# A change to a kernel

A Trainium2 kernel in Tile for eight cores. Each change is traced through the code before it is run; then its result is given, and at the end why.

## The inputs

From the reference program:

~~~python
D_MODEL = 1024
BATCH = 1
SEQ = 512
DEPTH = 1
D_MIX = D_MODEL
D_A = D_MIX // 2
A_GROUPS = 4
A_DH = D_A // A_GROUPS
A_CHUNK = 128
D_B = D_MIX - D_A
B_HEADS = 8
B_DH = D_B // B_HEADS
B_BLOCK = 256
B_TOPK = 3
B_QCHUNK = 64
D_IN_PROJ = 2 * D_A + 3 * D_B
D_PLE = 256
N_GROUPS = 4
EXP_PER_GROUP = 8
N_EXPERTS = N_GROUPS * EXP_PER_GROUP
D_FF_EXP = 256
TOP_K_EXP = 2
MOE_TCHUNK = 2048
EPS = 1e-6
NEG = -1e30
kernel_name = "hymba_gmlp_moba_hiermoe_block"
_drawn_inputs = setup_float32
def setup_float32(seed: int = 0) -> dict:
    key = jax.random.key(0)
    ks = jax.random.split(key, 24)
    f = jnp.float32
    nrm = lambda k, shape, s: jax.random.normal(k, shape, f) * s
    gain = lambda k, shape: 1.0 + 0.05 * jax.random.normal(k, shape, f)
    L = DEPTH
    return {
        "x": jax.random.normal(ks[0], (BATCH, SEQ, D_MODEL), f),
        "p": jax.random.normal(ks[1], (DEPTH, BATCH, SEQ, D_PLE), f),
        "g_mix": gain(ks[2], (L, D_MODEL)),
        "w_in": nrm(ks[3], (L, D_MODEL, D_IN_PROJ), D_MODEL ** -0.5),
        "g_v_a": gain(ks[4], (L, D_A)),
        "w_s": nrm(ks[5], (L, A_GROUPS, A_CHUNK, A_CHUNK), A_CHUNK ** -0.5),
        "b_s": 1.0 + 0.1 * jax.random.normal(ks[6], (L, A_GROUPS, A_CHUNK), f),
        "g_q": gain(ks[7], (L, B_DH)),
        "g_k": gain(ks[8], (L, B_DH)),
        "g_out_a": gain(ks[9], (L, D_A)),
        "g_out_b": gain(ks[10], (L, D_B)),
        "w_out": nrm(ks[11], (L, D_MIX, D_MODEL), D_MIX ** -0.5),
        "g_ffn": gain(ks[12], (L, D_MODEL)),
        "w_group": nrm(ks[13], (L, D_MODEL, N_GROUPS), D_MODEL ** -0.5),
        "w_expert": nrm(ks[14], (L, D_MODEL, N_EXPERTS), D_MODEL ** -0.5),
        "w_gate_e": nrm(ks[15], (L, N_EXPERTS, D_MODEL, D_FF_EXP), D_MODEL ** -0.5),
        "w_up_e": nrm(ks[16], (L, N_EXPERTS, D_MODEL, D_FF_EXP), D_MODEL ** -0.5),
        "w_down_e": nrm(ks[17], (L, N_EXPERTS, D_FF_EXP, D_MODEL), D_FF_EXP ** -0.5),
        "g_ple": gain(ks[18], (L, D_MODEL)),
        "w_ple": nrm(ks[19], (L, D_PLE, D_MODEL), D_PLE ** -0.5),
        "w_ple_gate": nrm(ks[20], (L, D_MODEL, D_MODEL), D_MODEL ** -0.5),
    }
def setup_float32(seed=0):
    import zlib
    import numpy as np
    out = dict(_drawn_inputs(seed))
    spreads = {}
    factors = {'g_ple': 8.0}
    for name, (base, spread) in spreads.items():
        noise = np.random.default_rng([zlib.crc32(name.encode()), seed]).standard_normal(out[name].shape)
        drawn = base * np.exp(spread * noise) if base else spread * noise
        out[name] = __import__('jax').numpy.asarray(drawn.astype(out[name].dtype))
    for name, factor in factors.items():
        out[name] = (out[name] * factor).astype(out[name].dtype)
    return out
def setup_inputs():
    return {k: jnp.asarray(v).astype(jnp.bfloat16) for k, v in setup_float32(0).items()}
~~~

## The kernel

This version passes the check below. Parts that the changes do not touch are left out, as marked.

~~~python
import concourse.bass as bass
from concourse import mybir
from concourse.masks import make_identity
# ... lines 4 to 9 stand in the diff
ALL = ("core_a", "core_b", "hbm")
GRP = ("core_a", "core_b")
RG = [list(range(8))]
EPS = 1e-6
NEG = -1e30
def input_shard_spec():
    return {
        "p": (None, None, ALL, None),
# ... lines 18 to 26 stand in the diff
    V, A, G, T, S = nc.vector, nc.scalar, nc.gpsimd, nc.tensor, nc.sync
# ... lines 28 to 34 stand in the diff
            if tag is None:
                return sb.tile(shape, dt, name=name)
            return sb.tile(shape, dt, name=name, tag=tag, bufs=bufs)
# ... lines 38 to 44 stand in the diff
                T.matmul(wmb[:], lhsT=ones[:], rhs=ones[:].unsqueeze(1).to_broadcast([128, 4, 128]), start=True, stop=True)
        ones = st([128, 128], BF, "ones")
        V.memset(ones[:], 1.0)
        g_raw = st([8, 128], BF, "g_raw")
        A.dma_start(out=g_raw[:], in_=ins["g_mix"][0].rearrange("(k p) -> k p", p=128))
        x_sb = st([128, 4, 1024], BF, "x_sb", "x8")
        xv = ins["x"][0].rearrange("(n p) d -> p n d", p=128)
        for j in range(4):
            S.dma_start(out=x_sb[:, j], in_=xv[:, j])
        w = st([128, 8, 384], BF, "w")
        W = ins["w_in"][0].rearrange("(k p) c -> p k c", p=128)
        own = pid * 64
        S.dma_start(out=w[:, :, 0:64], in_=W[:, :, bass.ds(own, 64)])
        S.dma_start(out=w[:, :, 64:192], in_=W[:, :, bass.ds(512 + (pid // 2) * 128, 128)])
        for i in range(3):
            S.dma_start(out=w[:, :, 192 + i * 64:256 + i * 64], in_=W[:, :, bass.ds(1024 + 512 * i + own, 64)])
        idn = st([128, 128], BF, "idn")
        make_identity(nc, idn[:])
        r_raw = st([32, 128], BF, "r_raw")
        V.memset(r_raw[:], 0.0)
        ws_raw = st([128, 128], BF, "ws_raw")
        gv_b = st([128, 64], BF, "gv_b")
        G.dma_start(out=r_raw[24:25, 0:64], in_=ins["g_q"][0:1])
        G.dma_start(out=r_raw[25:26, 0:64], in_=ins["g_k"][0:1])
        G.dma_start(out=r_raw[26:27], in_=ins["b_s"][0])
        G.dma_start(out=ws_raw[:], in_=ins["w_s"][0, 0])
        G.dma_start(out=gv_b[:], in_=ins["g_v_a"][0:1].to_broadcast([128, 64]))
        cmask = st([128, 128], BF, "cmask")
        V.memset(cmask[:], 0.0)
        G.affine_select(out=cmask[:], in_=cmask[:], compare_op=ALU.is_ge, fill=NEG, base=0,
                        pattern=[[-1, 128]], channel_multiplier=1)
        G.dma_start(out=r_raw[0:8], in_=ins["g_ffn"][0].rearrange("(k p) -> k p", p=128))
        G.dma_start(out=r_raw[8:16], in_=ins["g_ple"][0].rearrange("(k p) -> k p", p=128))
        G.dma_start(out=r_raw[16:24, 0:64], in_=ins["g_out_a"][0].rearrange("(k p) -> k p", p=64))
        G.dma_start(out=r_raw[16:24, 64:128], in_=ins["g_out_b"][0].rearrange("(k p) -> k p", p=64))
        epst = st([128, 1], F32, "epst")
        V.memset(epst[:], EPS)
        hones = st([128, 128], BF, "hones")
        V.memset(hones[:], 0.0)
        V.memset(hones[0:64, 0:64], 1.0)
        V.memset(hones[64:128, 64:128], 1.0)
# ... lines 86 to 93 stand in the diff
        S.dma_start(out=xo_raw[:], in_=ins["x"][0, bass.ds(own, 64)])
        wo = st([128, 8, 1024], BF, "wo")
        S.dma_start(out=wo[0:64], in_=ins["w_out"][0, 0:512].rearrange("(r p) d -> p r d", p=64))
        S.dma_start(out=wo[64:128], in_=ins["w_out"][0, 512:1024].rearrange("(r p) d -> p r d", p=64))
        wr = st([128, 8, 36], BF, "wr")
        S.dma_start(out=wr[:, :, 0:32], in_=ins["w_expert"][0].rearrange("(k p) e -> p k e", p=128))
        S.dma_start(out=wr[:, :, 32:36], in_=ins["w_group"][0].rearrange("(k p) e -> p k e", p=128))
        p_sb = st([64, 256], BF, "p_sb")
        S.dma_start(out=p_sb[:], in_=ins["p"][0, 0])
        wp = st([128, 2, 1024], BF, "wp")
        S.dma_start(out=wp[:], in_=ins["w_ple"][0].rearrange("(k p) d -> p k d", p=128))
        wg = st([128, 4, 8, 256], BF, "wg")
        wu = st([128, 4, 8, 256], BF, "wu")
        wd = st([128, 4, 2, 1024], BF, "wd")
        wpg = st([128, 8, 1024], BF, "wpg")
        slots = {"g": (wg, "w_gate_e"), "u": (wu, "w_up_e"), "d": (wd, "w_down_e")}
        def load_w(names, gate=None):
            for nm in names.split():
                if nm[0] == "p":
                    h = int(nm[1])
                    dst = wpg[:, 4 * h:4 * h + 4]
                    src = ins["w_ple_gate"][0, 512 * h:512 * h + 512].rearrange("(k p) d -> p k d", p=128)
# ... lines 116 to 122 stand in the diff
        load_w("g0 u0 d0 g1 u1")
        A.preload_act_table_set("natural_log_exp_and_others")
        warm(5)
        t = pt("gt")
        T.transpose(t[:, 0:8], g_raw[:], idn[0:8, 0:8])
        gmx = st([128, 8], F32, "gmx")
        V.tensor_copy(gmx[:], t[:, 0:8])
        xT = st([128, 8, 512], BF, "xT", "xT8")
        junk = st([128, 1024], BF, "junk", "junk")
        ssx = st([128, 4], F32, "ssx")
        for j in range(4):
            t = pt("xt")
            for k in range(8):
                T.transpose(t[:, k * 128:(k + 1) * 128], x_sb[:, j, k * 128:(k + 1) * 128], idn[:])
            V.tensor_tensor(xT[:, :, j * 128:(j + 1) * 128], t[:].rearrange("p (k q) -> p k q", k=8),
                            gmx[:].unsqueeze(2).to_broadcast([128, 8, 128]), op=ALU.mult)
            A.activation(junk[:], x_sb[:, j], AF.Square, accum_out=ssx[:, j:j + 1])
            warm(1)
        rsx = st([128, 4], F32, "rsx")
        lnx = st([128, 4], F32, "lnx")
        A.activation(lnx[:], ssx[:], AF.Ln, bias=epst[:, 0:1], scale=1.0 / 1024)
        A.activation(rsx[:], lnx[:], AF.Exp, scale=-0.5)
        A.preload_act_table(AF.Gelu_apprx_tanh)
        ga = st([128, 4, 192], BF, "ga")
        qkv = st([128, 4, 3, 64], BF, "qkv")
        for i in range(4):
            a = pm("pa")
            for k in range(8):
                T.matmul(a[:, 0:192], lhsT=xT[:, k, i * 128:(i + 1) * 128], rhs=w[:, k, 0:192], start=k == 0, stop=k == 7)
            A.activation(ga[:, i], a[:, 0:192], AF.Gelu_apprx_tanh, scale=rsx[:, i:i + 1])
        A.preload_act_table_set("natural_log_exp_and_others")
        ssqk = st([128, 4, 2], F32, "ssqk")
        sqk = st([128, 4, 128], BF, "sqk")
        for i in range(4):
            a = pm("pb")
            for k in range(8):
                T.matmul(a[:, 0:192], lhsT=xT[:, k, i * 128:(i + 1) * 128], rhs=w[:, k, 192:384], start=k == 0, stop=k == 7)
            A.activation(sqk[:, i], a[:, 0:128], AF.Square, scale=rsx[:, i:i + 1])
            V.reduce_sum(ssqk[:, i], sqk[:, i].rearrange("p (a b) -> p a b", a=2), axis=AX)
            V.tensor_scalar(qkv[:, i].rearrange("p a b -> p (a b)"), a[:, 0:192], rsx[:, i:i + 1], None, op0=ALU.mult)
        lnq = st([128, 8], F32, "lnq")
        rsqk = st([128, 4, 2], F32, "rsqk")
        A.activation(lnq[:], ssqk[:].rearrange("p i a -> p (i a)"), AF.Ln, bias=epst[:, 0:1], scale=1.0 / 64)
        A.activation(rsqk[:].rearrange("p i a -> p (i a)"), lnq[:], AF.Exp, scale=-0.5)
        qn = st([128, 4, 2, 64], BF, "qn")
        V.tensor_tensor(qn[:], qkv[:, :, 0:2], rsqk[:].unsqueeze(3).to_broadcast([128, 4, 2, 64]), op=ALU.mult)
        t = pt("gt2")
        T.transpose(t[:, 0:32], r_raw[:], idn[0:32, 0:32])
        gT = st([128, 32], F32, "gT")
        V.tensor_copy(gT[:], t[:, 0:32])
        gqk = st([64, 1], F32, "gqk")
        V.scalar_tensor_tensor(out=gqk[:], in0=gT[0:64, 24:25], scalar=0.125, in1=gT[0:64, 25:26], op0=ALU.mult, op1=ALU.mult)
        wst = st([128, 128], BF, "wst")
        G.affine_select(out=ws_raw[:], in_=ws_raw[:], compare_op=ALU.is_ge, fill=0.0, base=0,
                        pattern=[[-1, 128]], channel_multiplier=1)
        t = pt("wt")
        T.transpose(t[:, 0:128], ws_raw[:], idn[:])
        V.tensor_copy(wst[:], t[:, 0:128])
        gav = ga[:, :, 64:192]
        sqv = st([128, 4, 128], BF, "sqv")
        V.tensor_tensor(sqv[:], gav, gav, op=ALU.mult)
        ssv = st([128, 4], F32, "ssv")
        V.reduce_sum(ssv[:], sqv[:], axis=AX)
        rsv = st([128, 4], F32, "rsv")
        lnv = st([128, 4], F32, "lnv")
        A.activation(lnv[:], ssv[:], AF.Ln, bias=epst[:, 0:1], scale=1.0 / 128)
        A.activation(rsv[:], lnv[:], AF.Exp, scale=-0.5)
        warm(4)
        tk = pt("tk")
        tq = pt("tq")
        for a, tt in ((1, tk), (0, tq)):
            for i in range(4):
                T.transpose(tt[0:64, i * 128:(i + 1) * 128], qn[:, i, a], idn[:])
        qT = st([64, 512], BF, "qT")
        kT = st([64, 512], BF, "kT")
        A.activation(kT[:], tk[0:64, 0:512], AF.Copy)
        V.tensor_scalar(qT[:], tq[0:64, 0:512], gqk[:, 0:1], None, op0=ALU.mult)
        warm(2)
        nmx = st([128, 4], F32, "nmx")
        rsum = st([128, 4], F32, "rsum")
# ... lines 203 to 205 left out
        for i in (3, 2, 1, 0):
            n = (i + 1) * 128
            s = sc[i] = pm("sc")
            T.matmul(s[:, 0:n], lhsT=qT[:, i * 128:n], rhs=kT[:, 0:n], start=True, stop=False)
            T.matmul(s[:, i * 128:n], lhsT=idn[:], rhs=cmask[:], start=False, stop=True)
            V.tensor_reduce(nmx[:, i:i + 1], s[:, 0:n], axis=AX, op=ALU.max, negate=True)
            pr[i] = st([128, n], BF, "pr%d" % i)
            A.activation(pr[i][:], s[:, 0:n], AF.Exp, bias=nmx[:, i:i + 1], accum_out=rsum[:, i:i + 1])
            V.reciprocal(rinv[:, i:i + 1], rsum[:, i:i + 1])
            V.tensor_scalar(pr[i][:], pr[i][:], rinv[:, i:i + 1], None, op0=ALU.mult)
        vn = st([128, 4, 64], BF, "vn")
        for i in range(4):
            V.scalar_tensor_tensor(out=vn[:, i], in0=ga[:, i, bass.ds(64 + vhalf, 64)], scalar=rsv[:, i:i + 1], in1=gv_b[:], op0=ALU.mult, op1=ALU.mult)
        mx = pm("mx")
        T.matmul(mx[:, 0:256], lhsT=wst[:], rhs=vn[:].rearrange("p i b -> p (i b)"), start=True, stop=True)
        ya = st([128, 4, 64], BF, "ya")
        V.scalar_tensor_tensor(out=ya[:], in0=mx[:, 0:256].rearrange("p (i b) -> p i b", i=4), scalar=gT[:, 26:27], in1=ga[:, :, 0:64], op0=ALU.add, op1=ALU.mult)
        warm(4)
        yT = st([128, 512], BF, "yT", "yT")
        o = pm("o")
# ... lines 226 to 229 left out
        def pv(i):
            for b in range(i + 1):
                T.matmul(o[64:128, i * 128:(i + 1) * 128], lhsT=qkv[:, b, 2], rhs=prT[i][:, b * 128:(b + 1) * 128], start=b == 0, stop=b == i)
        tp = pt("tp")
        for i in (3, 2):
            for b in range(i + 1):
                T.transpose(tp[:, (3 - i) * 512 + b * 128:(3 - i) * 512 + (b + 1) * 128], pr[i][:, b * 128:(b + 1) * 128], idn[:])
            n = (i + 1) * 128
            if i == 3:
                V.tensor_copy(prT3[:], tp[:, 0:n])
            else:
                A.activation(prT2[:], tp[:, 512:512 + n], AF.Copy)
        ty = pt("ty")
        for i in range(4):
            T.transpose(ty[0:64, i * 128:(i + 1) * 128], ya[:, i], idn[:])
        A.activation(yT[0:64], ty[0:64, 0:512], AF.Copy)
        pv(3)
        tp = pt("tp1")
        for i in (1, 0):
            for b in range(i + 1):
                T.transpose(tp[:, (1 - i) * 256 + b * 128:(1 - i) * 256 + (b + 1) * 128], pr[i][:, b * 128:(b + 1) * 128], idn[:])
        V.tensor_copy(prT10[:], tp[:, 0:384])
        pv(2)
        A.activation(yT[64:128, 256:512], o[64:128, 256:512], AF.Copy)
        pv(1)
        pv(0)
        V.tensor_copy(yT[64:128, 0:256], o[64:128, 0:256])
        yr = st([128, 8, 64], BF, "yr")
        with tc.collective(replica_groups=RG, shared_outs=[yr[:]], sems=1) as cc:
            (rv,) = cc.sems
            inc = cc.remote_dma_broadcast_einops(yr[:], yT[:], remote_sem=rv, rearrange="R p (S t) -> S p R t")
            cc.wait_inc(rv, inc, acquire=[yr[:]])
        def bk(g):
            return g.unsqueeze(2).to_broadcast([128, 8, 64])
        def bt(r):
            return r.unsqueeze(1).to_broadcast([128, 8, 64])
        def colsum_rsqrt(s, n, name):
            ln = st([128, 64], F32, name + "l")
            rs = st([128, 64], F32, name + "r")
            A.activation(ln[:], s[:, 0:64], AF.Ln, bias=epst[:, 0:1], scale=1.0 / n)
            A.activation(rs[:], ln[:], AF.Exp, scale=-0.5)
            return rs
        t = pt("xot")
        for k in range(8):
            T.transpose(t[:, k * 64:(k + 1) * 64], xo_raw[:, k * 128:(k + 1) * 128], idn[0:64, 0:64])
        xo = st([128, 8, 64], BF, "xo")
        V.tensor_copy(xo[:].rearrange("p k t -> p (k t)"), t[:, 0:512])
        tpp = pt("tpp")
        for k in range(2):
            T.transpose(tpp[:, k * 64:(k + 1) * 64], p_sb[:, k * 128:(k + 1) * 128], idn[0:64, 0:64])
        pTs = st([128, 2, 64], BF, "pTs")
        V.tensor_copy(pTs[:].rearrange("p k t -> p (k t)"), tpp[:, 0:128])
        pp = pm("pp")
        for m in range(8):
            for k in range(2):
                T.matmul(pp[:, m * 64:(m + 1) * 64], lhsT=wp[:, k, m * 128:(m + 1) * 128], rhs=pTs[:, k], start=k == 0, stop=k == 1)
        ple = st([128, 8, 64], BF, "ple")
        A.activation(ple[:].rearrange("p m t -> p (m t)"), pp[:], AF.Copy)
        wrf = st([128, 8, 36], F32, "wrf")
        V.tensor_tensor(wrf[:], wr[:], gT[:, 0:8].unsqueeze(2).to_broadcast([128, 8, 36]), op=ALU.mult)
        warm(6)
        ysq = st([128, 8, 64], BF, "ysq", "sq")
        V.tensor_tensor(ysq[:], yr[:], yr[:], op=ALU.mult)
        s = pm("cs")
        for k in range(8):
            T.matmul(s[:, 0:64], lhsT=hones[:], rhs=ysq[:, k], start=k == 0, stop=k == 7)
        rsy = colsum_rsqrt(s, 512, "rsy")
        yg = st([128, 8, 64], F32, "yg")
        V.tensor_tensor(yg[:], yr[:], bk(gT[:, 16:24]), op=ALU.mult)
        yn = st([128, 8, 64], BF, "yn")
        V.tensor_tensor(yn[:], yg[:], bt(rsy[:]), op=ALU.mult)
        load_w("d1 g2 u2 d2", yr[0:1, 0, 0:1])
        warm(5)
        h = st([128, 8, 64], F32, "h")
        hg = st([128, 8, 64], BF, "hg")
        hsq = st([128, 8, 64], BF, "hsq", "sq")
        ph = [pm("pha"), pm("phb")]
        for hh in range(2):
            m4 = slice(4 * hh, 4 * hh + 4)
            for m in range(4):
                for r in range(8):
                    T.matmul(ph[hh][:, m * 64:(m + 1) * 64], lhsT=wo[:, r, (4 * hh + m) * 128:(4 * hh + m + 1) * 128], rhs=yn[:, r], start=r == 0, stop=r == 7)
            V.tensor_tensor(h[:, m4], ph[hh][:, 0:256].rearrange("p (m t) -> p m t", m=4), xo[:, m4], op=ALU.add)
# ... lines 313 to 320 stand in the diff
                T.transpose(th[0:64, (k % 4) * 128:(k % 4 + 1) * 128], hg[:, k], idn[:])
            if hh:
                V.tensor_copy(snd[:, 512:1024], th[0:64, 0:512])
            else:
                A.activation(snd[:, 0:512], th[0:64, 0:512], AF.Copy)
        for k in range(8):
            T.matmul(pl[0:64, 0:36], lhsT=h[:, k], rhs=wrf[:, k], start=k == 0, stop=k == 7)
        for k in range(8):
            T.matmul(ph2[0:64, 0:1], lhsT=hsq[:, k], rhs=ones[:, 0:1], start=k == 0, stop=k == 7)
        hx = st([128, 4, 1024], BF, "hx", "x8")
        with tc.collective(replica_groups=RG, shared_outs=[hx[:]], sems=1) as cc:
            (rv,) = cc.sems
            inc = cc.remote_dma_broadcast_einops(hx[:], snd[:], remote_sem=rv, repeat="R (j p) f -> S (R p) j f", sizes={"j": 4})
            cc.wait_inc(rv, inc, acquire=[hx[:]])
        lnh = st([64, 1], F32, "lnh")
# ... lines 336 to 342 stand in the diff
        gm = st([64, 8], F32, "gm")
        gi = st([64, 8], U32, "gi")
        V.max(gm[:], lg[:, 32:40])
        ngm = st([64, 1], F32, "ngm")
        V.tensor_scalar(ngm[:], gm[:, 0:1], -1.0, None, op0=ALU.mult)
        gex = st([64, 4], F32, "gex")
        gsum = st([64, 1], F32, "gsum")
        A.activation(gex[:], lg[:, 32:36], AF.Exp, bias=ngm[:, 0:1], accum_out=gsum[:])
        V.max_index(gi[:], gm[:], lg[:, 32:40])
        gif = st([64, 1], F32, "gif")
        V.tensor_copy(gif[:], gi[:, 0:1])
        pen = st([64, 4], F32, "pen")
        V.tensor_scalar(pen[:], iota32[:, 0:4], gif[:, 0:1], NEG, op0=ALU.not_equal, op1=ALU.mult)
        em = st([64, 4, 8], F32, "em")
        V.tensor_tensor(em[:], lg[:, 0:32].rearrange("p (g e) -> p g e", g=4), pen[:].unsqueeze(2).to_broadcast([64, 4, 8]), op=ALU.add)
        e8 = st([64, 8], F32, "e8")
        ei = st([64, 8], U32, "ei")
        emf = em[:].rearrange("p g e -> p (g e)")
        V.max(e8[:], emf)
        dl = st([64, 1], F32, "dl")
        V.tensor_tensor(dl[:], e8[:, 1:2], e8[:, 0:1], op=ALU.subtract)
        ex = st([64, 1], F32, "ex")
        A.activation(ex[:], dl[:], AF.Exp)
        A.preload_act_table(AF.Silu)
        V.max_index(ei[:], e8[:], emf)
        eif = st([64, 2], F32, "eif")
        V.tensor_copy(eif[:], ei[:, 0:2])
        den = st([64, 1], F32, "den")
        V.scalar_tensor_tensor(out=den[:], in0=ex[:], scalar=1.0, in1=gsum[:], op0=ALU.add, op1=ALU.mult)
        cw = st([64, 2], F32, "cw")
        V.reciprocal(cw[:, 0:1], den[:])
        V.tensor_tensor(cw[:, 1:2], cw[:, 0:1], ex[:], op=ALU.mult)
        c1 = st([64, 32], F32, "c1")
        c2 = st([64, 32], F32, "c2")
        cmb = st([64, 33], BF, "cmb")
        V.tensor_copy(cmb[:, 32:33], rsh[:])
        V.tensor_scalar(c1[:], iota32[:], eif[:, 0:1], cw[:, 0:1], op0=ALU.is_equal, op1=ALU.mult)
        V.tensor_scalar(c2[:], iota32[:], eif[:, 1:2], cw[:, 1:2], op0=ALU.is_equal, op1=ALU.mult)
        V.tensor_tensor(cmb[:, 0:32], c1[:], c2[:], op=ALU.add)
        cx = st([128, 4, 33], BF, "cx")
        with tc.collective(replica_groups=RG, shared_outs=[cx[:]], sems=1) as cc:
            (rv,) = cc.sems
            inc = cc.remote_dma_broadcast_einops(cx[:], cmb[:], remote_sem=rv, repeat="R (j p) f -> S (R p) j f", sizes={"j": 4})
            cc.wait_inc(rv, inc, acquire=[cx[:]])
        load_w("g3 u3 d3 p0 p1", cx[0:1, 0, 0:1])
# ... lines 388 to 508 stand in the diff
        recs = [rec[:, a:a + n].rearrange("p m t2 t -> p (m t2 t)").rearrange("p (R f) -> p R f", R=8) for a, n in pieces]
        mo = st([128, 8, 512], BF, "mo", "mo", 1)
        mos = [mo[:, a:a + n].rearrange("p m f -> p (m f)").rearrange("p (S m t) -> p S m t", S=8, m=n) for a, n in pieces]
        with tc.collective(replica_groups=RG, shared_outs=[r for r in recs], sems=3) as cc:
            incs = []
# ... lines 514 to 521 stand in the diff
                cc.wait_inc(cc.sems[i], incs[i], acquire=[recs[i]])
# ... lines 523 to 533 stand in the diff
            V.tensor_tensor(h2[:, mm], pr2[:, 0:n * 64].rearrange("p (m t) -> p m t", m=n), h[:, mm], op=ALU.add)
            A.activation(qsq[:, mm], h2[:, mm], AF.Square)
            V.tensor_tensor(hp[:, mm], h2[:, mm], gT[:, 8 + a:8 + a + n].unsqueeze(2).to_broadcast([128, n, 64]), op=ALU.mult)
            for k in range(a, a + n):
                T.matmul(s[:, 0:64], lhsT=ones[:], rhs=qsq[:, k], start=k == 0, stop=k == 7)
            if i == 1:
                continue
            k0, k1 = (0, 4) if i == 0 else (4, 8)
            for m in range(8):
                for k in range(k0, k1):
                    T.matmul(pg[i // 2][:, m * 64:(m + 1) * 64], lhsT=wpg[:, k, m * 128:(m + 1) * 128], rhs=hp[:, k], start=k == k0, stop=k == k1 - 1)
        rsp = colsum_rsqrt(s, 1024, "rsp")
        A.preload_act_table(AF.Sigmoid)
        zl = st([128, 8, 64], F32, "zl")
        V.tensor_copy(zl[:].rearrange("p m t -> p (m t)"), pg[0][:])
        z = st([128, 8, 64], F32, "z")
        sg = st([128, 8, 64], BF, "sg")
        oT = st([128, 8, 64], BF, "oT")
        fin = [st([64, 512], BF, "fin%d" % i) for i in range(2)]
        fxt = st([128, 2, 4, 512], BF, "fxt", "x8")
        fx = [fxt[:, 0], fxt[:, 1]]
        ov = outs[0][0].rearrange("(P j) d -> P j d", j=4)
        with tc.collective(replica_groups=RG, shared_outs=fx, sems=2) as cc:
            incs = []
            for hh in range(2):
                m4 = slice(4 * hh, 4 * hh + 4)
                rb = rsp[:].unsqueeze(1).to_broadcast([128, 4, 64])
                V.tensor_tensor(z[:, m4], pg[1][:, 256 * hh:256 * hh + 256].rearrange("p (m t) -> p m t", m=4), zl[:, m4], op=ALU.add)
                V.tensor_tensor(z[:, m4], z[:, m4], rb, op=ALU.mult)
                A.activation(sg[:, m4], z[:, m4], AF.Sigmoid)
                V.tensor_tensor(sg[:, m4], sg[:, m4], ple[:, m4], op=ALU.mult)
                V.tensor_tensor(oT[:, m4].rearrange("p m (j q) -> p m q j", j=4), sg[:, m4].rearrange("p m (q j) -> p m q j", j=4), h2[:, m4].rearrange("p m (q j) -> p m q j", j=4), op=ALU.add)
                to = pt("to")
                for m in range(4):
                    T.transpose(to[0:64, m * 128:(m + 1) * 128], oT[:, 4 * hh + m], idn[:])
                if hh:
                    A.activation(fin[hh][:], to[0:64, 0:512], AF.Copy)
                else:
                    V.tensor_copy(fin[hh][:], to[0:64, 0:512])
                incs.append(cc.remote_dma_broadcast_einops(fx[hh], fin[hh][:], remote_sem=cc.sems[hh], repeat="R (j p) f -> S (R p) j f", sizes={"j": 4}))
            for hh in range(2):
                cc.wait_inc(cc.sems[hh], incs[hh], acquire=[fx[hh]])
        for hh in range(2):
            (S if hh else A).dma_start(out=ov[:, :, 512 * hh:512 * hh + 512], in_=fx[hh])
~~~

## The check

Each version is built for the chip and then run in the instruction-level simulator with its race detector on. The run must end, and the outputs must be finite and agree with the reference within bounds. A version can fail by a data race, a semaphore race, a deadlock, NaN or inf, wrong values, a read of memory that it has not written, or a refusal by the build. The simulator fills memory that was never written with NaN and refuses most reads of bytes that still belong to an earlier tile. Tile gives a tile its slot at its first write; tiles of one tag take their slots in the order in which the code first writes them, while other ready work may be reordered; a deadlock over slots is found when the kernel is built.

## Change 1, to the kernel above

~~~diff
--- before.py
+++ after.py
@@ -4,6 +4,7 @@
 BF = mybir.dt.bfloat16
 F32 = mybir.dt.float32
 U32 = mybir.dt.uint32
+I32 = mybir.dt.int32
 AF = mybir.ActivationFunctionType
 ALU = mybir.AluOpType
 AX = mybir.AxisListType.X
@@ -18,9 +19,6 @@
         "g_v_a": (None, ALL),
         "w_s": (None, GRP, None, None),
         "b_s": (None, GRP, None),
-        "w_gate_e": (None, ALL, None, None),
-        "w_up_e": (None, ALL, None, None),
-        "w_down_e": (None, ALL, None, None),
     }
 def kernel(tc, ins, outs):
     nc = tc.nc
@@ -28,7 +26,6 @@
     pid = S.partition_id()
     pidv = V.partition_id()
     vhalf = (pidv % 2) * 64
-    eoff = pidv * 4
     order = tc.manual_schedule(engines={mybir.EngineType.PE, mybir.EngineType.Activation})
     with tc.sbuf_pool(name="sb", bufs=1) as sb, tc.psum_pool(name="ps", bufs=1) as ps, order:
         def st(shape, dt, name, tag=None, bufs=1):
@@ -38,7 +35,11 @@
         def pt(name):
             return ps.tile([128, 1024], BF, name=name, tag="t", bufs=2)
         def pm(name):
-            return ps.tile([128, 512], F32, name=name, tag="m", bufs=5)
+            bank[0] = (bank[0] + 1) % 5
+            return ps.tile([128, 512], F32, name=name, tag="m%d" % bank[0], bufs=1)
+        def ptf(name):
+            return ps.tile([128, 512], F32, name=name, tag="t", bufs=2)
+        bank = [0]
         wmb = ps.tile([128, 512], F32, name="wmb", tag="wm", bufs=1)
         def warm(n):
             for _ in range(n):
@@ -86,8 +87,12 @@
         ltri = st([128, 128], BF, "ltri")
         G.affine_select(out=ltri[:], in_=ones[:], compare_op=ALU.is_gt, fill=0.0, base=0,
                         pattern=[[1, 128]], channel_multiplier=-1)
-        iota1 = st([128, 128], BF, "iota1")
-        G.iota(iota1[:], pattern=[[1, 128]], base=1, channel_multiplier=0, allow_small_or_imprecise_dtypes=True)
+        zer = st([128, 128], BF, "zer")
+        G.memset(zer[:], 0.0)
+        yTp = st([128, 8, 384], BF, "yTp")
+        G.memset(yTp[:], 0.0)
+        iota1 = st([128, 256], BF, "iota1")
+        G.iota(iota1[:], pattern=[[1, 256]], base=1, channel_multiplier=0, allow_small_or_imprecise_dtypes=True)
         iota32 = st([64, 32], F32, "iota32")
         G.iota(iota32[:], pattern=[[1, 32]], base=0, channel_multiplier=0, allow_small_or_imprecise_dtypes=True)
         xo_raw = st([64, 1024], BF, "xo_raw")
@@ -116,7 +121,7 @@
                 else:
                     t, key = slots[nm[0]]
                     dst = t[:, int(nm[1])]
-                    src = ins[key][0, int(nm[1])].rearrange("(k p) f -> p k f", p=128)
+                    src = ins[key][0, bass.ds(pid + 8 * int(nm[1]), 1)].rearrange("o (k p) f -> p (o k) f", p=128)
                 if gate is not None:
                     G.tensor_copy(dst[0:1, 0, 0:1], gate)
                 S.dma_start(out=dst, in_=src)
@@ -313,8 +318,8 @@
             V.tensor_tensor(hg[:, m4], h[:, m4], gT[:, 4 * hh:4 * hh + 4].unsqueeze(2).to_broadcast([128, 4, 64]), op=ALU.mult)
             A.activation(hsq[:, m4], h[:, m4], AF.Square)
         snd = st([64, 1024], BF, "snd")
-        pl = pm("pl")
-        ph2 = pm("hs")
+        pl = ptf("pl")
+        ph2 = ptf("hs")
         for hh in range(2):
             th = pt("th")
             for k in range(4 * hh, 4 * hh + 4):
@@ -336,7 +341,11 @@
         rsh = st([64, 1], F32, "rsh")
         A.activation(lnh[:], ph2[0:64, 0:1], AF.Ln, bias=epst[0:64, 0:1], scale=1.0 / 1024)
         A.activation(rsh[:], lnh[:], AF.Exp, scale=-0.5)
-        warm(8)
+        bank[0] = 4
+        G0, G1, GU, Y0, Y1 = (pm(n) for n in ("G0", "G1", "GU", "Y0", "Y1"))
+        for bk_ in (G0, G1, GU, Y0, Y1):
+            T.matmul(bk_[:], lhsT=zer[:], rhs=ones[:].unsqueeze(1).to_broadcast([128, 4, 128]), start=True, stop=True)
+        warm(3)
         lg = st([64, 40], F32, "lg")
         V.memset(lg[:], NEG)
         V.tensor_scalar(lg[:, 0:36], pl[0:64, 0:36], rsh[:, 0:1], None, op0=ALU.mult)
@@ -388,121 +397,171 @@
         macc = st([128, 8, 512], BF, "macc", "xT8")
         G.memset(macc[:], 0.0)
         co = st([128, 4, 5], F32, "co")
-        V.tensor_copy(co[:, :, 0:4], cx[:, :, bass.ds(eoff, 4)])
+        V.tensor_copy(co[:, :, 0:4].unsqueeze(3), cx[:, :, 0:32].rearrange("p j (g e) -> p j g e", e=8)[:, :, :, bass.ds(pidv, 1)])
         V.tensor_copy(co[:, :, 4:5], cx[:, :, 32:33])
         mk = st([128, 4, 4], BF, "mk")
         V.tensor_scalar(mk[:], co[:, :, 0:4], 0.0, None, op0=ALU.is_gt)
-        pk = pm("pk")
+        pk = ptf("pk")
         pkv = pk[:, 0:16].rearrange("p (j e) -> p j e", j=4)
         T.matmul(pk[:, 0:16], lhsT=ltri[:], rhs=mk[:].rearrange("p j e -> p (j e)"), start=True, stop=False)
         for j in range(3):
             T.matmul(pkv[:, j + 1:4], lhsT=ones[:], rhs=mk[:, j:j + 1].to_broadcast([128, 3 - j, 4]), start=False, stop=j == 2)
         rk = st([128, 16], F32, "rk")
         V.scalar_tensor_tensor(out=rk[:], in0=pk[:, 0:16], scalar=1.0, in1=mk[:].rearrange("p j e -> p (j e)"), op0=ALU.add, op1=ALU.mult)
-        pn = pm("pn")
+        pn = ptf("pn")
         for j in range(4):
             T.matmul(pn[:, 0:4], lhsT=ones[:], rhs=mk[:, j], start=j == 0, stop=j == 3)
+        cnt = st([1, 4], F32, "cnt")
+        V.tensor_copy(cnt[:], pn[0:1, 0:4])
+        nf = st([1, 8], F32, "nf")
+        V.tensor_scalar(nf[:, 0:4], cnt[:], 64.0, 128.0, op0=ALU.max, op1=ALU.min)
+        ni = st([1, 8], I32, "ni")
+        V.tensor_copy(ni[:, 0:4], nf[:, 0:4])
+        _, width = nc.values_load_multi_w_load_instructions(ni[0:1, 0:4], engines=[mybir.EngineType.PE], min_val=64, max_val=128)
+        regs = []
+        for e in range(4):
+            r = T.shape_register(e)
+            T.move_shape([r], [[(1, width[e])]])
+            regs.append(r)
         P = st([128, 4, 4, 128], BF, "P")
-        Q = st([128, 4, 4, 128], BF, "Q")
-        def onehots(e):
+        for e in range(4):
             for j in range(4):
-                V.tensor_scalar(P[:, e, j], iota1[:], rk[:, j * 4 + e:j * 4 + e + 1], co[:, j, 4:5], op0=ALU.is_equal, op1=ALU.mult)
-        def onehots_c(e):
+                V.tensor_scalar(P[:, e, j], iota1[:, 0:128], rk[:, j * 4 + e:j * 4 + e + 1], co[:, j, 4:5], op0=ALU.is_equal, op1=ALU.mult)
+            if e:
+                continue
+            off = st([128, 4], F32, "off")
+            V.memset(off[:, 0:1], 0.0)
+            V.tensor_copy(off[:, 1:2], pn[:, 0:1])
+            V.tensor_tensor(off[:, 2:3], off[:, 1:2], pn[:, 1:2], op=ALU.add)
+            V.tensor_tensor(off[:, 3:4], off[:, 2:3], pn[:, 2:3], op=ALU.add)
+            pks = st([128, 4, 4], F32, "pks")
+            V.tensor_tensor(pks[:], rk[:].rearrange("p (j e) -> p j e", j=4), off[:].unsqueeze(1).to_broadcast([128, 4, 4]), op=ALU.add)
+            V.tensor_tensor(pks[:], pks[:], mk[:], op=ALU.mult)
+            prk = st([128, 4], F32, "prk")
+            V.reduce_sum(prk[:], pks[:], axis=AX)
+            cw1 = st([128, 4], F32, "cw1")
+            V.reduce_sum(cw1[:], co[:, :, 0:4], axis=AX)
+            Q = st([128, 4, 256], BF, "Q")
             for j in range(4):
-                V.tensor_scalar(Q[:, e, j], iota1[:], rk[:, j * 4 + e:j * 4 + e + 1], co[:, j, e:e + 1], op0=ALU.is_equal, op1=ALU.mult)
+                G.tensor_scalar(Q[:, j], iota1[:], prk[:, j:j + 1], cw1[:, j:j + 1], op0=ALU.is_equal, op1=ALU.mult)
+            V.tensor_scalar(ni[:, 4:7], off[0:1, 1:4], 256.0, None, op0=ALU.min)
+            _, start = nc.values_load_multi_w_load_instructions(ni[0:1, 4:7], engines=[mybir.EngineType.DVE, mybir.EngineType.Activation], min_val=0, max_val=256)
+            tot = st([1, 8], F32, "tot")
+            V.tensor_reduce(tot[:, 0:1], cnt[:], axis=AX, op=ALU.max)
+            V.reduce_sum(tot[:, 1:2], cnt[:], axis=AX)
+            V.tensor_scalar(tot[:, 2:3], tot[:, 0:1], 128.0, None, op0=ALU.is_gt)
+            V.tensor_scalar(tot[:, 3:4], tot[:, 1:2], 256.0, None, op0=ALU.is_gt)
+            V.tensor_tensor(tot[:, 2:3], tot[:, 2:3], tot[:, 3:4], op=ALU.max)
+            for i in range(4):
+                V.tensor_scalar(tot[:, 4 + i:5 + i], tot[:, 0:1], 128.0 * i, None, op0=ALU.is_gt)
+            V.reduce_sum(tot[:, 3:4], tot[:, 4:8], axis=AX)
+            V.tensor_tensor(ni[:, 7:8], tot[:, 2:3], tot[:, 3:4], op=ALU.mult)
         def gather(e):
             xe = st([128, 8, 128], BF, "xe", "xe", 2)
-            for hh in range(2):
-                g = pm("g")
+            for hh, g in enumerate((G0, G1)):
                 for m in range(4):
                     mm = hh * 4 + m
                     for j in range(4):
-                        T.matmul(g[:, m * 128:(m + 1) * 128], lhsT=hx[:, j, mm * 128:(mm + 1) * 128], rhs=P[:, e, j], start=j == 0, stop=j == 3)
+                        T.matmul(g[:, m * 128:(m + 1) * 128].shape_from_register(regs[e]), lhsT=hx[:, j, mm * 128:(mm + 1) * 128], rhs=P[:, e, j].shape_from_register(regs[e]), start=j == 0, stop=j == 3)
                 if hh:
                     A.activation(xe[:, 4:8].rearrange("p m s -> p (m s)"), g[:], AF.Copy)
                 else:
                     V.tensor_copy(xe[:, 0:4].rearrange("p m s -> p (m s)"), g[:])
             return xe
-        def scat(e, out):
-            tsc = pt("tsc")
-            for j in range(4):
-                T.transpose(tsc[:, j * 128:(j + 1) * 128], Q[:, e, j], idn[:])
-            V.tensor_copy(out.rearrange("p (R j q) -> p j R q", R=8, j=4), tsc[:, 0:512].rearrange("p (j R q) -> p j R q", j=4, R=8))
         def gate_up(e, xe):
-            gu = pm("gu")
             for m, wt in enumerate((wg, wg, wu, wu)):
                 f = (m % 2) * 128
                 for k in range(8):
-                    T.matmul(gu[:, m * 128:(m + 1) * 128], lhsT=wt[:, e, k, f:f + 128], rhs=xe[:, k], start=k == 0, stop=k == 7)
+                    T.matmul(GU[:, m * 128:(m + 1) * 128].shape_from_register(regs[e]), lhsT=wt[:, e, k, f:f + 128], rhs=xe[:, k].shape_from_register(regs[e]), start=k == 0, stop=k == 7)
             sl = st([128, 256], BF, "sl", "sl", 2)
-            A.activation(sl[:], gu[:, 0:256], AF.Silu)
+            A.activation(sl[:], GU[:, 0:256], AF.Silu)
             aT = st([128, 2, 128], BF, "aT", "aT", 2)
-            V.tensor_tensor(aT[:].rearrange("p f s -> p (f s)"), gu[:, 256:512], sl[:], op=ALU.mult)
+            V.tensor_tensor(aT[:].rearrange("p f s -> p (f s)"), GU[:, 256:512], sl[:], op=ALU.mult)
             return aT
-        def down(e, aT, out):
-            for hh in range(2):
-                d = pm("d")
-                for f in range(2):
-                    T.matmul(d[:], lhsT=aT[:, f], rhs=wd[:, e, f, hh * 512:(hh + 1) * 512], start=f == 0, stop=f == 1)
+        def down(e, aT):
+            o_ = start[e - 1] if e else 0
+            for hh, y in enumerate((Y0, Y1)):
+                for m in range(4):
+                    for f in range(2):
+                        mm = hh * 4 + m
+                        T.matmul(y[:, m * 128:(m + 1) * 128].shape_from_register(regs[e]), lhsT=wd[:, e, f, mm * 128:(mm + 1) * 128], rhs=aT[:, f].shape_from_register(regs[e]), start=f == 0, stop=f == 1)
+                yv = y[:].rearrange("p (m s) -> p m s", m=4)
                 if hh:
-                    A.activation(out[:, 512:1024], d[:], AF.Copy)
+                    A.activation(yTp[:, 4:8, bass.ds(o_, 128)], yv, AF.Copy)
                 else:
-                    V.tensor_copy(out[:, 0:512], d[:])
-        Sc = st([128, 4, 512], BF, "Sc")
-        ye = st([128, 4, 1024], BF, "ye")
+                    V.tensor_copy(yTp[:, 0:4, bass.ds(o_, 128)], yv)
+        Sc = st([128, 2, 512], BF, "Sc")
+        ye = st([128, 2, 1024], BF, "ye")
         xe, aT = {}, {}
-        onehots(0)
-        onehots(1)
         xe[0] = gather(0)
-        onehots_c(0)
-        onehots(2)
         xe[1] = gather(1)
-        cnt = st([1, 4], F32, "cnt")
-        V.tensor_copy(cnt[:], pn[0:1, 0:4])
-        cmx = st([1, 1], F32, "cmx")
-        V.tensor_reduce(cmx[:], cnt[:], axis=AX, op=ALU.max)
-        th3 = st([1, 3], F32, "th3")
-        for i in range(3):
-            V.tensor_scalar(th3[:, i:i + 1], cmx[:], 128.0 * (i + 1), None, op0=ALU.is_gt)
-        npf = st([1, 1], F32, "npf")
-        V.reduce_sum(npf[:], th3[:], axis=AX)
-        npi = st([1, 1], mybir.dt.int32, "npi")
-        V.tensor_copy(npi[:], npf[:])
-        npass = nc.values_load(npi[0:1, 0:1], min_val=0, max_val=3)
-        scat(0, Sc[:, 0])
-        onehots_c(1)
-        onehots(3)
         aT[0] = gate_up(0, xe[0])
         xe[2] = gather(2)
-        scat(1, Sc[:, 1])
-        onehots_c(2)
+        npass = nc.values_load(ni[0:1, 7:8], min_val=0, max_val=4)
         aT[1] = gate_up(1, xe[1])
-        down(0, aT[0], ye[:, 0])
+        down(0, aT[0])
         xe[3] = gather(3)
-        scat(2, Sc[:, 2])
-        onehots_c(3)
         aT[2] = gate_up(2, xe[2])
-        down(1, aT[1], ye[:, 1])
-        scat(3, Sc[:, 3])
+        down(1, aT[1])
         aT[3] = gate_up(3, xe[3])
-        down(2, aT[2], ye[:, 2])
-        down(3, aT[3], ye[:, 3])
+        down(2, aT[2])
+        tsc = pt("tsc")
+        for b in range(2):
+            for j in range(4):
+                T.transpose(tsc[:, b * 512 + j * 128:b * 512 + (j + 1) * 128], Q[:, j, b * 128:(b + 1) * 128], idn[:])
+            V.tensor_copy(Sc[:, b].rearrange("p (R j q) -> p j R q", R=8, j=4), tsc[:, b * 512:b * 512 + 512].rearrange("p (j R q) -> p j R q", j=4, R=8))
+        down(3, aT[3])
+        for b in range(2):
+            tye = pt("tye")
+            for m in range(8):
+                T.transpose(tye[:, m * 128:(m + 1) * 128], yTp[:, m, b * 128:(b + 1) * 128], idn[:])
+            if b:
+                A.activation(ye[:, b], tye[:], AF.Copy)
+            else:
+                V.tensor_copy(ye[:, b], tye[:])
         with tc.If(npass > 0):
-            with tc.For_i(0, npass, 1):
-                V.tensor_scalar(rk[:], rk[:], -128.0, None, op0=ALU.add)
-                for e in range(4):
-                    onehots(e)
-                    onehots_c(e)
-                    xo_ = gather(e)
+            V.memset(Sc[:], 0.0)
+            with tc.For_i(0, 4, 1) as e:
+                rke = st([128, 4], F32, "rke")
+                V.tensor_copy(rke[:].unsqueeze(2), rk[:].rearrange("p (j e) -> p j e", j=4)[:, :, bass.ds(e, 1)])
+                coe = st([128, 4], F32, "coe")
+                V.tensor_copy(coe[:].unsqueeze(2), co[:, :, bass.ds(e, 1)])
+                with tc.For_i(0, npass, 1):
+                    Px = P[:, 0]
+                    Qx = P[:, 1]
+                    for j in range(4):
+                        V.tensor_scalar(Px[:, j], iota1[:, 0:128], rke[:, j:j + 1], co[:, j, 4:5], op0=ALU.is_equal, op1=ALU.mult)
+                        V.tensor_scalar(Qx[:, j], iota1[:, 0:128], rke[:, j:j + 1], coe[:, j:j + 1], op0=ALU.is_equal, op1=ALU.mult)
+                    V.tensor_scalar(rke[:], rke[:], -128.0, None, op0=ALU.add)
+                    xx = st([128, 8, 128], BF, "xx", "xe", 2)
+                    for mm in range(8):
+                        g = (G0, G1)[mm // 4]
+                        for j in range(4):
+                            T.matmul(g[:, (mm % 4) * 128:(mm % 4 + 1) * 128], lhsT=hx[:, j, mm * 128:(mm + 1) * 128], rhs=Px[:, j], start=j == 0, stop=j == 3)
+                        if mm % 4 == 3:
+                            V.tensor_copy(xx[:, mm - 3:mm + 1].rearrange("p m s -> p (m s)"), g[:])
+                    tx = pt("tx")
+                    for j in range(4):
+                        T.transpose(tx[:, j * 128:(j + 1) * 128], Qx[:, j], idn[:])
                     Sx = st([128, 512], BF, "Sx", "yT")
-                    scat(e, Sx[:])
-                    ao = gate_up(e, xo_)
+                    V.tensor_copy(Sx[:].rearrange("p (R j q) -> p j R q", R=8, j=4), tx[:, 0:512].rearrange("p (j R q) -> p j R q", j=4, R=8))
+                    for m, wt in enumerate((wg, wg, wu, wu)):
+                        f = (m % 2) * 128
+                        for k in range(8):
+                            T.matmul(GU[:, m * 128:(m + 1) * 128], lhsT=wt[:, bass.ds(e, 1), k, f:f + 128], rhs=xx[:, k], start=k == 0, stop=k == 7)
+                    sx = st([128, 256], BF, "sx", "sl", 2)
+                    A.activation(sx[:], GU[:, 0:256], AF.Silu)
+                    ax = st([128, 2, 128], BF, "ax", "aT", 2)
+                    V.tensor_tensor(ax[:].rearrange("p f s -> p (f s)"), GU[:, 256:512], sx[:], op=ALU.mult)
                     yx = st([128, 1024], BF, "yx", "junk")
-                    down(e, ao, yx[:])
+                    for hh, y in enumerate((Y0, Y1)):
+                        for f in range(2):
+                            T.matmul(y[:], lhsT=ax[:, f], rhs=wd[:, bass.ds(e, 1), f, hh * 512:(hh + 1) * 512], start=f == 0, stop=f == 1)
+                        V.tensor_copy(yx[:, hh * 512:(hh + 1) * 512], y[:])
                     for m in range(8):
-                        q = pm("qx")
-                        T.matmul(q[:], lhsT=yx[:, m * 128:(m + 1) * 128], rhs=Sx[:], start=True, stop=True)
-                        V.tensor_tensor(macc[:, m], q[:], macc[:, m], op=ALU.add)
+                        g = (G0, G1)[m % 2]
+                        T.matmul(g[:], lhsT=yx[:, m * 128:(m + 1) * 128], rhs=Sx[:], start=True, stop=True)
+                        V.tensor_tensor(macc[:, m], g[:], macc[:, m], op=ALU.add)
         A.preload_act_table_set("natural_log_exp_and_others")
         pieces = ((0, 4), (4, 2), (6, 2))
         rec = st([128, 8, 8, 64], BF, "rec")
@@ -514,8 +573,8 @@
             for i, (a, n) in enumerate(pieces):
                 for m in range(n):
                     q = pm("q")
-                    for e in range(4):
-                        T.matmul(q[:], lhsT=ye[:, e, (a + m) * 128:(a + m + 1) * 128], rhs=Sc[:, e], start=e == 0, stop=e == 3)
+                    for b in range(2):
+                        T.matmul(q[:], lhsT=ye[:, b, (a + m) * 128:(a + m + 1) * 128], rhs=Sc[:, b], start=b == 0, stop=b == 1)
                     V.tensor_tensor(mos[i][:, :, m], q[:].rearrange("p (S t) -> p S t", S=8), macc[:, a + m].rearrange("p (S t) -> p S t", S=8), op=ALU.add)
                 incs.append(cc.remote_dma_broadcast_einops(recs[i], mos[i].rearrange("p S m t -> p S (m t)"), remote_sem=cc.sems[i], rearrange="R p S f -> S p R f"))
             for i in range(3):
@@ -523,11 +582,13 @@
         h2 = st([128, 8, 64], F32, "h2")
         qsq = st([128, 8, 64], BF, "qsq", "sq")
         hp = st([128, 8, 64], BF, "hp")
-        s = pm("cs")
+        s = ptf("cs")
+        bank[0] = 2
         pg = [pm("pga"), pm("pgb")]
         warm(3)
         for i, (a, n) in enumerate(pieces):
             mm = slice(a, a + n)
+            bank[0] = i - 1 if i else 4
             pr2 = pm("pr2")
             for r in range(8):
                 T.matmul(pr2[:, 0:n * 64], lhsT=idn[:], rhs=recs[i][:, r], start=r == 0, stop=r == 7)
~~~

### Trace

1. The hunks in order.
 - `I32` is added.
 - The three expert weights lose their shard spec, and `eoff` goes.
 - `pm` now rotates over tags m0..m4 with one buffer each; `ptf` is an fp32 tile on tag "t".
 - `zer`, `yTp` [128,8,384] and a 256-wide `iota1` are added.
 - `load_w` picks expert `pid + 8*i`.
 - `pl` and `ph2` move to tag "t".
 - G0, G1, GU, Y0 and Y1 become standing banks, filled by zero matmuls.
 - `co` is indexed by `pidv`.
 - `ni`, PE widths and shape registers are added, as are the packed ranks `prk` and `start`; `cnt` moves up and `Q` becomes [128, 4, 256].
 - Gather, gate/up and down use the register widths; `yTp` is transposed into `ye`, and `Sc` shrinks to two blocks.
 - The fallback under `If` is rewritten.
 - The tail sums two blocks and sets `bank[0]` by hand.

2. PSUM count: "m0".."m4" is five banks, "t" two, "wm" one, so eight in all. `pt` is 1024 bf16 = 2048 bytes and `ptf` 512 fp32 = 2048 bytes, so they share slots exactly.

3. Can the rotation put two live tiles in one bank? The first `pm` call gives m1.
 - pa takes m1,2,3,4 and pb m0,1,2,3.
 - sc for i=3,2,1,0 takes m4,0,1,2; mx takes m3; o takes m4.
 - o is first written in `pv(3)`, after sc[3] was read by its max and Exp, which feed `pr[3]` and the transposes. No cycle.
 - pp takes m0, cs m1, pha m2, phb m3. `bank[0] = 4` makes G0..Y1 m0..m4, and the earlier tenants all have readers that precede in the code.
 - The eight q tiles take m0,1,2,3,4,0,1,2. With `bank[0] = 2`, pga is m3 and pgb m4. The pr2 tiles take m0 (4+1 mod 5), m1, m2. None meets pga or pgb.

4. Tag "t": `pl` and `ph2` are named before `th`, but slots go by first write: th, th, pl, ph2. The th readers are the two `snd` copies, which do not depend on pl. pk and pn take the slots of pl and ph2, freed when `lg` is made and by the Ln. tsc and tye follow pn, whose readers are `cnt` and `off`. In the tail, s holds one slot and the two `to` tiles come after `rsp` has read s. This closes.

5. Is an expert matched with its own weights? `bass.ds(pid + 8 * int(nm[1]), 1)` loads expert 8g+pid into slot g, at most 7+24=31 of 32, and unsharded inputs hold all 32. `co` takes `[..., bass.ds(pidv, 1)]` of the (g e) view with e=8, i.e. column 8g+pid. Same expert. The rearranged source is [128,8,256], or [128,2,1024] for down, equal to the destinations.

6. `prk` sums the masked rank over the four slots. Could a token hold two experts of one core? `pen` puts NEG on every group but one, so both choices lie in one group; a core owns one expert in each group. Hence at most one nonzero term, and `cw1` is that term's weight.

7. Packed ranks: rk is 1-based, and off = 0, n0, n0+n1, n0+n1+n2, read from pn, whose rows all hold the counts because lhsT is all ones. With counts 30, 40, 25, 35, expert 1 occupies ranks 31..70, hence columns 30..69, matching `start[0]`=30. iota reaches 256, which bf16 represents exactly. An unselected token has rank 0 and matches nothing.

8. Register widths: max(n,64) capped at 128. What lies past the width? With width 64, columns 64..127 of each G0 section hold the zeros of `zer` times ones, or an older expert's finite values. The full-bank copies into xe therefore read written memory. GU is likewise zeroed before its full Silu read, and Y0/Y1 before `yv`. `start=True` clears bits over the bank, not data, as the Trainium skill states under PSUM; each section finishes its j or k loop before the next starts, so no open sum is lost.

9. `down(e)` writes 128 columns at o_. Expert 0 covers 0..127, expert 1 overwrites from 30, expert 2 from 70, expert 3 from 95. Junk past an expert's count is overwritten by the next; the last leaves junk at 130..222, but Q has no hit there, so finite times zero adds nothing. The largest end is 256+128=384, the tile's width. Columns not reached hold `G.memset(yTp[:], 0.0)`. The writes are in code order on the same tile, so Tile orders them even though V may be reordered.

10. Overflow: `tot[2]` is set when a count exceeds 128 or the total exceeds 256. `tot[4:8]` counts thresholds 0,128,256,384, so a maximum of 150 gives 2 passes. Then `Sc` is zeroed and all experts are recomputed into macc, so nothing is doubled. `rke` starts at rk and drops 128 after both one-hots are built; first pass ranks 1..128, second 129..256. P is dead by then and may be overwritten. GU and the Y banks are fully rewritten at 128 or 512 columns. The operands `wt[:, bass.ds(e, 1), k, f:f + 128]` carry an extra unit dim: 128 elements per partition still; how the builder treats it does not show, nor does its handling of shape registers.

11. Register loads: ni[0:4] are written before the PE load, ni[4:7] before the V/Activation load, ni[7] before `values_load`. Could they wait on each other? PE waits for cnt, which waits for pn, which precedes on PE. Activation waits for off, which needs only pn. No back edge exists.

12. New operands: `G.tensor_scalar` touches only SBUF (iota1, prk, cw1, Q). `off[:, 2:3]` takes one PSUM input. Sums are fp32. PSUM writes are fp32, or bf16 transposes of even, aligned 128 columns. SBUF: yTp adds 6144 bytes and iota1 and zer 512, while Q, Sc and ye give back 8192; no growth there beyond small tiles.

13. Layout of `ye`: transposing yTp[:, m, block] gives slot rows by d columns at m*128, which the tail reads as `ye[:, b, (a+m)*128...]`; Sc block b is the transpose of Q's block b in the same (R j q) order as before. Consistent.

14. No step led to a fault. The riskiest access is the full-bank read of GU and G0 past the register width; the `T.matmul(bk_[:], lhsT=zer[:], ...)` loop closes it. What remains is builder treatment of shape registers and dynamic lhsT slices. The forecast is that it passes.

Verdict before the run: it passes the check (chance of passing: 77 in 100).

### Result

The version passed the check.

## Why change 1 passed

A near version deadlocked:

~~~text
concourse.bass_interp.DeadlockException: Deadlock detected!
Tile pr2_1544 (needed by I-1545, InstMatmult from kernel.py::592) is waiting for a slot of tag 'm3' of pool 'ps' (bufs=1); all of that tag's slots are held by cs_1476.
If the tiles on a line above must be live at the same time, raise bufs= for their tag or give some of them another tag.
Core 0, ins I-1546, InstMatmult from kernel.py::592 deadlocked waiting for instruction I-1545, InstMatmult from kernel.py::592 to start in instruction I-1546
Core 0, ins I-1547, InstMatmult from kernel.py::592 deadlocked waiting for instruction I-1546, InstMatmult from kernel.py::592 to start in instruction I-1547
[cut]
~~~

From that version to this one:

~~~diff
--- before.py
+++ after.py
@@ -583,9 +583,11 @@
         qsq = st([128, 8, 64], BF, "qsq", "sq")
         hp = st([128, 8, 64], BF, "hp")
-        s = pm("cs")
+        s = ptf("cs")
+        bank[0] = 2
         pg = [pm("pga"), pm("pgb")]
         warm(3)
         for i, (a, n) in enumerate(pieces):
             mm = slice(a, a + n)
+            bank[0] = i - 1 if i else 4
             pr2 = pm("pr2")
             for r in range(8):
~~~

The most fragile place is the tail, where single-buffer PSUM tags are handed out by `pm` through `bank[0] = (bank[0] + 1) % 5`, while several accumulators stay live together. `s` is written in every piece and read only by `colsum_rsqrt` after the loop; `pg[0]` and `pg[1]` are also read only after it. So every `pr2` after the first must avoid `s`; `pg[1]` is first written only after the last `pr2` has been read.

In the passing version `s = ptf("cs")` puts the column sum on tag "t". `bank[0] = 2` restates where the q tiles leave the rotation, so pga is "m3" and pgb "m4". `bank[0] = i - 1 if i else 4` then gives pr2 "m0", "m1", "m2". No `pr2` meets a live accumulator.

In the near version the eight `q` tiles end on "m2", so `s = pm("cs")` takes "m3", pga "m4", pgb "m0", and the three `pr2` calls take "m1", "m2", "m3". The third needs the slot of cs, yet cs is released only after `rsp`, which needs the third piece's column sums, made from that `pr2`. The message names this pair: pr2_1544 waits for 'm3', held by cs_1476. The rule is in the message: a tag with bufs=1 cannot hold two tiles that must be live together.

On a chip. No chip run of this version is shown, and a pass in the simulator leaves that open.

The trace in hindsight. The forecast was right. Step 3 decided it, recounting the q tiles to "m2" and pga, pgb and pr2 to m3, m4 and m0, m1, m2; step 4 placed `s` on "t" safely beside the two `to` tiles.



Step 10 left open the operands `wt[:, bass.ds(e, 1), k, f:f + 128]` and the shape registers; step 14 repeated that doubt. The pass settles that the build accepts both. Whether the run entered the `If` arm is not shown.

To carry over. When a PSUM pool with several buffers is split into rotating single-buffer tags, count the rotation to each accumulator kept live across a loop, and check that no tile made inside the loop takes its tag before its last reader.
